# A change to a kernel

A Trainium2 kernel in Tile. Each change is traced through the code before it is run; then its result is given, and at the end why.

## The inputs

From the reference program:

~~~python
D_MODEL = 2048
BATCH = 1
SEQ = 1024
DEPTH = 1
DEC_BATCH = 8
DEC_SEQ = 8
PAST_LEN = 8192
PAGE_SIZE = 128
W_A = D_MODEL // 2
GROUP_A = 16
N_GROUPS_A = W_A // GROUP_A
P_STATE = 64
W_B = D_MODEL // 2
N_HEADS_B = 4
DK_B = W_B // 2 // N_HEADS_B
DV_B = W_B // N_HEADS_B
GATE_RANK = 16
GATE_TAU = 16.0
CHUNK = 16
EPS = 1e-6
IN_SPLITS = (W_A, W_A, N_HEADS_B * DK_B, N_HEADS_B * DK_B, W_B, W_B, GATE_RANK, D_MODEL, D_MODEL)
SPLIT_POINTS = tuple(int(s) for s in np.cumsum(IN_SPLITS)[:-1])
IN_COLS = int(sum(IN_SPLITS))
kernel_name = "hybrid_s5_gla_adaln_step"
_first_inputs = setup_inputs
_narrow_inputs = setup_inputs
~~~

The reference program's inputs, by name, type and shape:

~~~text
x_prompt: float32 [1, 1024, 2048]
x_sample: float32 [8, 8, 2048]
c_prompt: float32 [1, 2048]
c_sample: float32 [8, 2048]
state_ssm_re: float32 [1, 8, 64, 64]
state_ssm_im: float32 [1, 8, 64, 64]
state_gla: float32 [1, 8, 4, 128, 256]
w_ada: float32 [1, 2048, 6144]
b_ada: float32 [1, 6144]
norm_gain: float32 [1, 2048]
w_in: float32 [1, 2048, 9232]
lambda_re: float32 [1, 64, 64]
lambda_im: float32 [1, 64, 64]
log_dt: float32 [1, 64]
ssm_b_re: float32 [1, 64, 64, 16]
ssm_b_im: float32 [1, 64, 64, 16]
ssm_c_re: float32 [1, 64, 16, 64]
ssm_c_im: float32 [1, 64, 16, 64]
d_skip: float32 [1, 1024]
w_glu: float32 [1, 1024, 1024]
b_glu: float32 [1, 1024]
w_gate_up: float32 [1, 16, 512]
b_gate: float32 [1, 512]
gla_norm_gain: float32 [1, 1024]
w_a_out: float32 [1, 1024, 2048]
w_b_out: float32 [1, 1024, 2048]
w_out: float32 [1, 2048, 2048]
final_norm_gain: float32 [2048]
~~~

## The kernel

This version passes the check below. Parts that the changes do not touch are left out, as marked.

~~~python
import math
from contextlib import ExitStack
import numpy as np
import concourse.bass as bass
import concourse.tile as tile
from concourse import mybir
from concourse.masks import make_identity
F32 = mybir.dt.float32
F32R = mybir.dt.float32r
U8 = mybir.dt.uint8
AF = mybir.ActivationFunctionType
ALU = mybir.AluOpType
PSUM = bass.MemoryType.PSUM
DRAM = bass.MemoryType.DRAM
P = 128
D = 2048
KT = D // P
NSEQ = 8
TS = 64
TP = 1024
T = TS + TP
CH = [(0, 320), (320, 384), (704, 384)]
FCH = [(0, 416), (416, 416), (832, 256)]
EPS = 1e-6
QK4 = 512
class Hybrid:
    def __init__(self, ctx, tc, a):
        self.ctx, self.tc, self.nc, self.a = ctx, tc, tc.nc, a
        self.steps = self.gates = iter(())
        self.ticks = (7,)
        self.bgq = tc.nc.sync
    def pool(self, name, bufs=1, space=None, ctx=None):
        kw = {} if space is None else {"space": space}
        return (ctx or self.ctx).enter_context(self.tc.tile_pool(name=name, bufs=bufs, **kw))
    def wsplit(self, src, pool=None):
        nc = self.nc
        self.nraw = getattr(self, "nraw", 0) + 1
        if pool is None or self.nraw % 2:
            raw = self.wp.tile([P, QK4], F32, tag="wraw", name="wraw", bufs=2)
        else:
            raw = pool.tile([P, QK4], F32, tag="wraw", name="wraw3", bufs=2)
        nc.sync.dma_start(raw, src)
        hi = self.wp.tile([P, QK4], F32R, tag="whi", name="whi", bufs=6)
        nc.scalar.activation(hi, raw, AF.Copy)
        lo = self.wp.tile([P, QK4], F32R, tag="wlo", name="wlo", bufs=6)
        nc.vector.tensor_tensor(lo, raw, hi.bitcast(F32), ALU.subtract)
        return hi, lo
    def wload(self, w, j, nk):
        return [self.wsplit(w[j][:, q * QK4:(q + 1) * QK4]) for q in range(nk // 4)]
    def mm3(self, ps, wq, act, k, sl, start, stop):
        nc = self.nc
        hi, lo = wq[k // 4]
        c = slice((k % 4) * P, (k % 4 + 1) * P)
        ah, al = act[k]
        nc.tensor.matmul(ps, hi[:, c], ah[:, sl], start=start, stop=False)
        nc.tensor.matmul(ps, hi[:, c], al[:, sl], start=False, stop=False)
        nc.tensor.matmul(ps, lo[:, c], ah[:, sl], start=False, stop=stop)
    def product(self, w, js, act, evict, kouter=False):
        nk = len(act)
        if kouter:
            for _ in self.product_k(w, js, act, nk, evict):
                pass
            return
        for j in js:
            wq = self.wload(w, j, nk)
            for c, (t0, n) in enumerate(CH):
                ps = self.psum(True)
                for k in range(nk):
                    self.mm3(ps[:, :n], wq, act, k, slice(t0, t0 + n), k == 0, k == nk - 1)
                    if k in self.ticks:
                        next(self.steps, None)
                evict(j, c, t0, n, ps)
                next(self.steps, None)
                next(self.gates, None)
    def product_k(self, w, js, act, nk, evict):
        if len(js) == 2:
            banks = [self.psum(i < 3) for i in range(6)]
            parts = [[(banks[3 * i + c][:, :n], t0, n) for c, (t0, n) in enumerate(CH)] for i in range(2)]
            shared = []
        else:
            banks = [self.psum(i < 4) for i in range(7)]
            parts = [[(banks[0][:, :384], 0, 384), (banks[1][:, :384], 384, 384), (banks[2][:, :320], 768, 320)]]
            parts += [[(banks[2 * i + 3], 0, 512), (banks[2 * i + 4][:, :448], 512, 448), (banks[i][:, 384:], 960, 128)] for i in range(2)]
            shared = banks[:2]
        if shared:
            zf = self.wp.tile([P, QK4], F32, tag="wraw", name="zf", bufs=2)
            self.nc.vector.memset(zf, 0.0)
            z = self.wp.tile([P, QK4], F32R, tag="whi", name="z", bufs=6)
            self.nc.scalar.activation(z, zf, AF.Copy)
            for b in shared:
                self.nc.tensor.matmul(b, z[:, :P], z, start=True, stop=False)
        for k0 in range(0, nk, 2):
            q = k0 // 4
            if k0 % 4 == 0:
                wq = [{q: self.wsplit(w[j][:, q * QK4:(q + 1) * QK4])} for j in js]
            yield
            for k in range(k0, k0 + 2):
                for i in range(len(js)):
                    for c, (ps, t0, n) in enumerate(parts[i]):
                        joint = bool(shared) and (i == 0 and c < 2 or i > 0 and c == 2)
                        self.mm3(ps, wq[i], act, k, slice(t0, t0 + n), k == 0 and not joint, k == nk - 1 and not (joint and i == 0))
        for i, j in enumerate(js):
            for c, (ps, t0, n) in enumerate(parts[i]):
                evict(j, c, t0, n, ps)
    def psum(self, main):
        if main:
            return self.pmm.tile([P, 512], F32, tag="mm", name="mm")
        return self.pbg.tile([P, 512], F32, tag="bg", name="bg")
    def rsqrt(self, out, v, tmp):
        nc = self.nc
        nc.scalar.activation(tmp, v, AF.Sqrt, bias=self.eps)
        nc.vector.reciprocal(out, tmp)
        self.newton(out, v, tmp)
    def newton(self, out, v, tmp):
        nc = self.nc
        nc.vector.tensor_tensor(tmp, out, out, ALU.mult)
        nc.vector.scalar_tensor_tensor(tmp, v, EPS, tmp, ALU.add, ALU.mult)
        nc.vector.tensor_scalar(tmp, tmp, -0.5, 1.5, ALU.mult, ALU.add)
        nc.vector.tensor_tensor(out, out, tmp, ALU.mult)
    def setup(self):
        nc, a = self.nc, self.a
        self.cp = self.pool("const")
        self.wp = self.pool("weights")
        self.ap = self.pool("acts")
        self.ep = self.pool("evict")
        self.dp = self.pool("scratch", space=DRAM)
        self.pmm = self.pool("pmm", bufs=4, space=PSUM)
        self.pbg = self.pool("pbg", bufs=4, space=PSUM)
        cp = self.cp
        self.eps = cp.tile([P, 1], F32, name="eps")
        nc.vector.memset(self.eps, EPS)
        self.ident = cp.tile([P, P], F32, name="ident")
        make_identity(nc, self.ident)
        self.eye = cp.tile([P, 32], F32, name="eye")
        nc.vector.tensor_tensor(self.eye, self.ident[:, 0:32], self.ident[:, 32:64], ALU.add)
        nc.vector.tensor_tensor(self.eye, self.eye, self.ident[:, 64:96], ALU.add)
        nc.vector.tensor_tensor(self.eye, self.eye, self.ident[:, 96:128], ALU.add)
        self.ones_d = cp.tile([P, P], F32, name="ones_d")
        nc.vector.memset(self.ones_d, 1.0 / D)
    def act(self, dt, name):
        return self.ap.tile([P, T], dt, tag="act", name=name, bufs=32)
    def ada_inputs(self):
        nc, a, cp = self.nc, self.a, self.cp
        ctile = self.wp.tile([P, QK4], F32, tag="wraw", name="ctile", bufs=2)[:, :KT * 9]
        nc.sync.dma_start(ctile, a["cT"])
        cs = self.wp.tile([P, QK4], F32, tag="wraw", name="cs", bufs=2)[:, :KT * 9]
        nc.scalar.activation(cs, ctile, AF.Silu)
        cv = cs.rearrange("p (k r) -> p k r", r=9)
        self.c32 = cp.tile([P, KT, 32], F32, name="c32")
        nc.vector.memset(self.c32, 0.0)
        nc.vector.tensor_copy(self.c32[:, :, 0:9], cv)
        self.b_ada = cp.tile([P, 48], F32, name="b_ada")
        nc.sync.dma_start(self.b_ada, a["b_ada"])
        self.mod = cp.tile([P, 48, 9], F32, name="mod")
    def ada_chunk(self, j, ps):
        nc, a = self.nc, self.a
        for k in range(0, KT, 4):
            pair = j % 8
            r = 7 - k // 4 - j // 8 * 4
            if (r + 1) * self.RAWN[pair] // 8 == r * self.RAWN[pair] // 8:
                raw = self.act(F32, "adaraw")[:, :1024]
            else:
                raw = self.adap.tile([P, 1024], F32, tag="raw", name="adaraw2", bufs=7)
            nc.sync.dma_start(raw, a["w_ada"][j][:, k * 256:(k + 4) * 256])
            self.ada_mm(ps, k, raw, 4)
        self.ada_out(j, ps)
    def ada_mm(self, ps, k0, raw, n):
        for k in range(k0, k0 + n):
            i = 32 * (k % 4)
            self.nc.tensor.matmul(ps[i:i + 32, :256], self.c32[:, k, :], raw[:, (k - k0) * 256:(k - k0 + 1) * 256],
                                  start=k < 4, stop=k >= KT - 4, tile_position=(0, i))
    def ada_out(self, j, ps):
        nc = self.nc
        m = self.wp.tile([P, 512], F32, tag="wlo", name="m", bufs=6)[:, :256]
        nc.scalar.activation(m, ps[:, :256], AF.Copy)
        for i in range(2):
            nc.tensor.transpose(ps[:, i * P:(i + 1) * P], m[:, i * P:(i + 1) * P], self.ident)
        mod = self.mod[:, 2 * j:2 * j + 2, :]
        nc.vector.tensor_reduce(mod, ps[:, :256].rearrange("p (i g r) -> p i r g", i=2, g=4)[:, :, 0:9, :], mybir.AxisListType.X, ALU.add)
        nc.vector.tensor_tensor(mod, mod, self.b_ada[:, 2 * j:2 * j + 2].unsqueeze(2).broadcast_to([P, 2, 9]), ALU.add)
    def norm_in(self):
        nc, a = self.nc, self.a
        self.x = []
        ones_32 = self.adap.tile([P, P], F32, name="ones_32")
# ... lines 185 to 197 left out
        self.rs = self.rp.tile([P, T], F32, tag="rs", name="rs")
        tmp = self.act(F32, "rt")
        for c, (t0, n) in enumerate(CH):
            part = self.ep.tile([P, 416], F32, tag="ev", name="part", bufs=3)
# ... lines 202 to 205 left out
        nc.scalar.activation(self.rs, tmp, AF.Exp, scale=-0.5)
        for c, (t0, n) in enumerate(CH):
            self.newton(self.rs[:, t0:t0 + n], pss[c][:, :n], tmp[:, t0:t0 + n])
    def modulate(self, k):
# ... lines 210 to 212 left out
        A = ep.tile([P, 9], F32, tag="modA", name="modA", bufs=2)
        nc.vector.tensor_scalar(A, self.mod[:, 16 + k, :], 1.0, gain, ALU.add, ALU.mult)
        B = self.mod[:, k, 8:9]
# ... lines 216 to 223 left out
        hi, lo = self.act(F32R, "hh"), self.act(F32R, "hl")
# ... lines 225 to 229 left out
    NPAR = 37
    RAWN = (7, 0, 2, 3, 4, 4, 5, 6)
    def s5_setup(self):
        nc, a = self.nc, self.a
        V = nc.vector
        self.s5par = self.dp.tile([P, 64, self.NPAR], F32, name="s5par")
        self.kd = [self.dp.tile([P, 240], F32, name=f"kd{u}") for u in range(16)]
        self.sgn = self.cp.tile([P, 2], F32, name="sgn")
# ... lines 238 to 242 left out
        with ExitStack() as ctx:
            sp = self.pool("s5setup", ctx=ctx)
            n = [0]
            def new(m):
                n[0] += 1
                return sp.tile([P, m * 64], F32, tag=f"s{n[0]}", name=f"s{n[0]}")
# ... lines 249 to 252 left out
            zero = sp.tile([P, 112], F32, name="zero")
# ... lines 254 to 258 left out
            MAGIC = 1.5 * 2.0 ** 23
            e1, e2, e3 = new(2), new(2), new(2)
            ei = sp.tile([P, 128], mybir.dt.int32, name="ei")
# ... lines 262 to 326 left out
            par = sp.tile([P, 64, self.NPAR], F32, name="par")
# ... lines 328 to 364 left out
    def s5_load(self, u):
        nc, a, sp = self.nc, self.a, self.sp
        self.par = sp.tile([P, 4, self.NPAR], F32, tag="par", name="par", bufs=2)
        nc.gpsimd.dma_start(self.par, self.s5par[:, 4 * u:4 * u + 4, :])
        self.bc = sp.tile([P, 4, 4, 16], F32, tag="bc", name="bc")
        nc.gpsimd.dma_start(self.bc, a["s5bc"][u])
    def s5_tables_a(self, u):
        nc, a, sp = self.nc, self.a, self.sp
        V = nc.vector
        mul, add, sub = ALU.mult, ALU.add, ALU.subtract
        par, bc = self.par, self.bc
        bn, bs, cn, cs = (bc[:, i] for i in range(4))
        def col(i):
            return par[:, :, i:i + 1].broadcast_to([P, 4, 16])
        bb32 = sp.tile([P, 4, 32], F32, tag="bb", name="bb")
        V.memset(bb32[:, :, 16:32], 0.0)
        bb = bb32[:, :, 0:16]
        bw = sp.tile([P, 4, 16], F32, tag="bw", name="bw")
        bt = sp.tile([P, 576], F32, tag="w1", name="bt", bufs=2)[:, :64].rearrange("p (g h) -> p g h", h=16)
# ... lines 384 to 390 left out
        def outer(out, pr, pi, n, x, y, op):
            sh = [P, 4, n, 16]
            t = sp.tile([P, 576], F32, tag="w1", name="w1", bufs=2)[:, :64 * n].rearrange("p (g t h) -> p g t h", g=4, h=16)
            V.tensor_tensor(out, pr.unsqueeze(3).broadcast_to(sh), x.unsqueeze(2).broadcast_to(sh), mul)
            V.tensor_tensor(t, pi.unsqueeze(3).broadcast_to(sh), y.unsqueeze(2).broadcast_to(sh), mul)
            V.tensor_tensor(out, out, t, op)
        bm = sp.tile([P, 4, 8, 16], F32, tag="w1", name="bm", bufs=2)
        outer(bm, par[:, :, 0:8][:, :, ::-1], par[:, :, 9:17][:, :, ::-1], 8, bb, bw, add)
        ca = sp.tile([P, 4, 9, 16], F32, tag="ca", name="ca", bufs=2)
        outer(ca, par[:, :, 0:9], par[:, :, 9:18], 9, cn, cs, sub)
        return par, bb32, bm, ca
    def s5_tables_b(self, u, tables):
        nc, a, sp = self.nc, self.a, self.sp
        V = nc.vector
        mul, add, sub = ALU.mult, ALU.add, ALU.subtract
        par, bb32, bm, ca = tables
        ps = self.psum(False)
        for g in range(4):
            nc.tensor.transpose(ps[:, g * P:(g + 1) * P], bm[:, g].rearrange("p t h -> p (t h)"), self.ident)
        bmT = sp.tile([P, 4, P], F32, tag="bmT", name="bmT")
# ... lines 411 to 415 left out
        kk = sp.tile([P, P], F32, tag="w1", name="kk", bufs=2)
# ... lines 417 to 420 left out
        tm = sp.tile([P, 4, P], F32, tag="tm", name="tm")
        for s in range(8):
            nc.gpsimd.dma_start(tm[16 * s:16 * s + 16], kd[0:16, :, 16 * (7 - s):16 * (7 - s) + P])
        rot = sp.tile([P, 2, 4, P], F32, tag="rot", name="rot")
        V.memset(rot[:, 0, :, 0:1], 1.0)
        V.memset(rot[:, 1, :, 0:1], 0.0)
        for j in range(7):
            m = 1 << j
            t = sp.tile([P, 576], F32, tag="w1", name="rt", bufs=2)[:, :8 * m].rearrange("p (r g c) -> p r g c", r=2, g=4)
# ... lines 430 to 437 left out
    def s5_inputs(self, u):
        nc, a, sp = self.nc, self.a, self.sp
        U = sp.tile([P, 4, 136], F32, tag="U", name="U", bufs=2)
        for g in range(4):
            r = (u % 2) * 64 + 16 * g
            self.bgq.dma_start(U[:, g, :], self.uscr[u // 2][r:r + 16].rearrange("h s c -> s h c"))
        s0 = sp.tile([P, 2, 4, 8], F32, tag="s0", name="s0")
        self.bgq.dma_start(s0, a["s5s0"][u])
        return U, s0
    def s5_unit_a(self, u, tables, inputs):
        nc, a, sp = self.nc, self.a, self.sp
        V = nc.vector
        mul, add, sub = ALU.mult, ALU.add, ALU.subtract
        par, bmT, ca, tm, rot = tables
        U, s0 = inputs
        X = sp.tile([P, 4, 137], F32, tag="X", name="X")
# ... lines 454 to 460 left out
        fin = sp.tile([P, 4, 9], F32, tag="fin", name="fin")
        ft = sp.tile([P, 4, 8], F32, tag="ft", name="ft")
# ... lines 463 to 469 left out
        def swapped():
            xs = sp.tile([P, 4, 136], F32, tag="xs", name="xs")[:, :, 0:P]
            self.bgq.dma_start(xs[0:64], z[64:128])
            self.bgq.dma_start(xs[64:128], z[0:64])
            return xs
# ... lines 475 to 489 left out
    def s5_unit_b(self, u, tables, inputs, Z):
# ... lines 491 to 493 left out
        y = sp.tile([P, 4, 136], F32, tag="xs", name="y")
        for h in range(2):
            ps = self.psum(False)
            for g in range(2):
                o = ps[:, g * 136:(g + 1) * 136]
                G = 2 * h + g
# ... lines 500 to 503 left out
    def s5_run(self):
# ... lines 505 to 513 left out
        for u in range(16):
            if u < 15:
                self.s5_load(u + 1)
            Z = self.s5_unit_a(u, tabs, x)
# ... lines 518 to 529 left out
    def evict_u(self, j, c, t0, n, ps):
        nc = self.nc
        if c == 0:
            self.ut = self.rp.tile([P, 8, 136], F32, tag="rs", name="ut")
        nc.scalar.activation(self.ut[:, :, t0 // 8:(t0 + n) // 8], ps[:, :n].rearrange("p (c s) -> p s c", s=8), AF.Copy)
        if c == len(CH) - 1:
            nc.scalar.dma_start(self.uscr[j], self.ut)
    def glr(self, h):
        nc, a = self.nc, self.a
        wg = self.wp.tile([P, QK4], F32, tag="wraw", name="wg", bufs=2)
        nc.sync.dma_start(wg[:, :256], a["w_glr"])
        w2 = self.wp.tile([P, KT, 32], F32R, tag="whi", name="wg2", bufs=6)
# ... lines 542 to 544 left out
        self.ga = self.dp.tile([96, T], F32, name="ga")
        for t0, n in CH:
# ... lines 547 to 550 left out
            e = self.ep.tile([P, 416], F32R, tag="ev", name="ev", bufs=3)
# ... lines 552 to 556 left out
    def evict_to(self, dst, scale=1.0):
        nc = self.nc
        def ev(j, c, t0, n, ps):
            e = self.ep.tile([P, 416], F32, tag="ev", name="ev", bufs=3)
            nc.scalar.activation(e[:, :n], ps[:, :n], AF.Copy, scale=scale)
            nc.scalar.dma_start(dst[j][:, t0:t0 + n], e[:, :n])
        return ev
    def evict_silu(self, dst):
        nc = self.nc
        def ev(j, c, t0, n, ps):
            e = self.ep.tile([P, 416], F32, tag="ev", name="ev", bufs=3)
            nc.scalar.activation(e[:, :n], ps[:, :n], AF.Sigmoid)
            nc.vector.tensor_tensor(e[:, :n], e[:, :n], ps[:, :n], ALU.mult)
            nc.scalar.dma_start(dst[j][:, t0:t0 + n], e[:, :n])
        return ev
    def evict_v(self, j0):
        nc = self.nc
        def ev(j, c, t0, n, ps):
            hd, half = (j - j0) // 2, (j - j0) % 2
            e = self.ep.tile([P, 416], F32, tag="ev", name="ev", bufs=3)
            nc.scalar.activation(e[:, :n], ps[:, :n], AF.Copy)
            pt = self.psum(False)
            blocks = [(0, 64), (64, 128), (192, 128)] if t0 == 0 else [(i * P, P) for i in range(3)]
            for i, (b0, bn) in enumerate(blocks):
                nc.tensor.transpose(pt[:bn, i * P:(i + 1) * P], e[:, b0:b0 + bn], self.ident)
            o = self.ep.tile([P, 416], F32, tag="ev", name="evt", bufs=3)
            first = 1 if t0 == 0 else 0
            b = (t0 + 64) // P
            if first:
                pt2 = self.psum(False)
                er = self.ep.tile([P, 416], F32, tag="ev", name="er", bufs=3)
                nc.scalar.activation(er[:, :256].rearrange("p (b r t) -> p b r t", r=4, t=8),
                                     ps[:, :TS].rearrange("p (b t) -> p b t", t=8).unsqueeze(2).broadcast_to([P, 8, 4, 8]), AF.Copy)
                for i in range(2):
                    nc.tensor.transpose(pt2[:, i * P:(i + 1) * P], er[:, i * P:(i + 1) * P], self.ident)
                o2 = self.ep.tile([P, 416], F32, tag="ev", name="ev2", bufs=3)[:, :256]
                nc.scalar.activation(o2, pt2[:, :256], AF.Copy)
                nc.scalar.dma_start(self.vrep[hd][:, :, half * P:(half + 1) * P], o2.rearrange("p (a c) -> p a c", a=2))
                nc.scalar.activation(o[:64, 0:P], pt[:64, 0:P], AF.Copy)
                nc.scalar.dma_start(self.vscr[hd][0, :64, half * P:(half + 1) * P], o[:64, 0:P])
            nc.scalar.activation(o[:, first * P:384], pt[:, first * P:384], AF.Copy)
            nc.scalar.dma_start(
                self.vscr[hd][b + first:b + 3, :, half * P:(half + 1) * P].rearrange("b p c -> p b c"),
                o[:, first * P:384].rearrange("p (b c) -> p b c", c=P))
        return ev
    def gla_pool(self, ctx):
        nc, a = self.nc, self.a
        self.gp = gp = self.pool("gla", ctx=ctx)
        self.masks = gp.tile([P, 5, 16], U8, name="masks")
        t = gp.tile([P, 512], F32, tag="on", name="maskf", bufs=2)[:, :5 * 16].rearrange("p (m t) -> p m t", t=16)
        self.bgq.dma_start(t, a["masks"])
        nc.vector.tensor_copy(self.masks, t)
        self.ones_h = gp.tile([P, P], F32, name="ones_h")
        nc.vector.memset(self.ones_h, 1.0 / 256)
        self.one1 = gp.tile([P, 1], F32, name="one1")
        nc.vector.memset(self.one1, 1.0)
        self.bg = gp.tile([P, 4], F32, name="bg")
        self.bgq.dma_start(self.bg, a["b_gate"])
        self.parts = gp.tile([P, 4], F32, name="parts")
        self.bgq.dma_start(self.parts, a["parts"])
        self.wgu = gp.tile([96, 512], F32R, name="wgu")
        wg = gp.tile([P, 512], F32, tag="on", name="wgraw", bufs=2)[:96]
# ... lines 619 to 621 left out
        self.rst = gp.tile([P, 64], F32, name="rst")
        nc.vector.memset(self.rst, 1.0)
        nc.vector.memset(self.rst.rearrange("p (b t) -> p b t", t=8)[:, :, 0:1], 0.0)
    def gla_load(self, hd, t0, n):
        nc, a, gp = self.nc, self.a, self.gp
        def new(tag, shape):
            return gp.tile(shape, F32, tag=tag, name=tag, bufs=2)
# ... lines 629 to 634 left out
        if n == 64:
            nc.vector.memset(qt[:, TS:TS + 32], 0.0)
            vi = self.gs.tile([64, 256], F32, tag="vi", name="vi")
# ... lines 638 to 645 left out
    def gla_run(self):
        units = [(hd, 0, 64) for hd in range(4)] + [(hd, 64 + 256 * i, 256) for i in range(4) for hd in range(4)]
        unit = lambda i: self.gla_unit(*units[i], self.nxt, units[i + 1] if i + 1 < len(units) else None)
        V = self.nc.vector
        with ExitStack() as ctx:
            self.gs = self.pool("samples", ctx=ctx)
            self.sc = self.gs.tile([64, 1, 64], F32, name="scs")
# ... lines 653 to 658 left out
        with ExitStack() as ctx:
            pp = self.pool("prompt", ctx=ctx)
            self.S = [pp.tile([P, 256], F32, name=f"St{h}") for h in range(4)]
            self.sc = pp.tile([P, 2, P], F32, name="scp")
# ... lines 663 to 666 left out
    def gla_unit(self, hd, t0, n, inputs, following):
        nc, a, gp = self.nc, self.a, self.gp
        V = nc.vector
        mul, add, sub = ALU.mult, ALU.add, ALU.subtract
# ... lines 671 to 677 left out
        def new(tag, w=256, bufs=1):
            return gp.tile([P, w], F32, tag=tag, name=tag, bufs=bufs)
        pg = self.psum(False)
        gr = gp.tile([96, 256], F32R, tag="gr", name="gr")[:, :n]
        nc.scalar.activation(gr, gt, AF.Copy)
        nc.tensor.matmul(pg[:, :n], self.wgu[:, hd * P:(hd + 1) * P], gr, start=True, stop=True)
        bias = self.bg[:, hd:hd + 1]
        t1, b = new("t1")[:, :n], new("b")[:, :n]
        nc.scalar.activation(t1, pg[:, :n], AF.Abs, bias=bias)
        nc.scalar.activation(t1, t1, AF.Exp, scale=-1.0)
        nc.scalar.activation(t1, t1, AF.Ln, bias=self.one1)
# ... lines 689 to 698 left out
        blk = lambda x, w: x.rearrange("p (b t) -> p b t", t=w)
        G = rows // 32
        sc = self.sc
        scd = new("scd", 64)[:rows, :ncs * 32].rearrange("p (c t) -> p c t", c=ncs)
        ps = self.psum(False)
# ... lines 704 to 714 left out
        def decays(m):
            w = 2 * m
            d, g = new("d", bufs=2)[:, :n], new("g", bufs=2)[:, :n]
            V.tensor_tensor(blk(d, w), blk(b, w), blk(b, w)[:, :, m - 1:m].broadcast_to([P, n // w, w]), sub)
            nc.scalar.activation(blk(d, w)[:, :, 0:m], blk(d, w)[:, :, 0:m], AF.Exp, scale=-sc16)
            nc.scalar.activation(blk(d, w)[:, :, m:w], blk(d, w)[:, :, m:w], AF.Exp, scale=sc16)
            V.tensor_tensor(blk(g, w)[:, :, 0:m], blk(d, w)[:, :, 0:m], blk(k, w)[:, :, 0:m], mul)
            V.tensor_tensor(blk(g, w)[:, :, m:w], blk(d, w)[:, :, m:w], blk(q, w)[:, :, m:w], mul)
            return g
# ... lines 724 to 743 left out
        last = ()
# ... lines 745 to 754 left out
        nc.scalar.activation(eb, b, AF.Exp, scale=sc16)
        V.tensor_tensor(blk(kd, cl), blk(b, cl), blk(b, cl)[:, :, cl - 1:cl].broadcast_to([P, n // cl, cl]), sub)
        nc.scalar.activation(kd, kd, AF.Exp, scale=-sc16)
# ... lines 758 to 772 left out
        kT = gp.tile([P, 256], F32R if samp else F32, tag="kT", name="kT")
        nc.scalar.activation(kT, pt[:, :256], AF.Copy)
        if samp:
# ... lines 776 to 778 left out
            vr = self.gs.tile([P, 2, 256], F32R, tag="vr", name="vr")
# ... lines 780 to 823 left out
        else:
# ... lines 825 to 827 left out
            S = self.S[hd]
# ... lines 829 to 846 left out
        pm = self.psum(False)
        nc.tensor.matmul(pm[:, :n], self.ones_h, osq[:, :n], start=True, stop=True)
        rs, rt = new("rsn")[:, :n], new("t1")[:, :n]
# ... lines 850 to 853 left out
    def ada_gates(self):
        nc, a = self.nc, self.a
        for j in range(16, 24):
            ps = self.psum(False)
            for k in range(0, KT, 8):
                raw = self.gp2.tile([P, 2048], F32, tag="raw", name="gateraw", bufs=3)
                nc.sync.dma_start(raw, a["w_ada"][j][:, k * 256:(k + 8) * 256])
                yield
                self.ada_mm(ps, k, raw, 8)
            yield
            self.ada_out(j, ps)
    def split_act(self, x, on_act=False, engine=None):
        nc = self.nc
        hi, lo = self.act(F32R, "ahi"), self.act(F32R, "alo")
        if on_act:
            nc.scalar.activation(hi, x, AF.Copy)
        else:
            nc.vector.tensor_copy(hi, x)
        (engine or nc.vector).tensor_tensor(lo, x, hi.bitcast(F32), ALU.subtract)
        return hi, lo
    def stage(self, name):
        return self.p2.tile([P, T], F32, tag="st", name=name, bufs=7)
    def gelu_y(self, i):
        nc = self.nc
        y = self.stage("yt")
        yv = y.rearrange("p (s c) -> p s c", s=8)
        for uu in range(2):
            for g in range(4):
                r = uu * 64 + g * 16
                nc.gpsimd.dma_start(yv[r:r + 16], self.yscr[2 * i + uu][:, g, :].rearrange("(t h) c -> h t c", h=16))
        g = self.stage("g")
        nc.scalar.activation(g.rearrange("p (c s) -> p c s", s=8), y.rearrange("p (s c) -> p c s", s=8), AF.Gelu_apprx_tanh)
        return self.split_act(g)
    def branch_a(self):
        nc, a = self.nc, self.a
        V = nc.vector
        g = [self.gelu_y(i) for i in range(8)]
        acts = []
        st = {}
        def ev(j, c, t0, n, ps):
            if c == 0:
                st["x"], st["z"] = self.stage("ax"), self.stage("az")
                nc.gpsimd.dma_start(st["z"], self.zas[j])
                V.tensor_tensor(st["x"], g[j][0].bitcast(F32), g[j][1].bitcast(F32), ALU.add)
                st["s"] = self.stage("as")
            s = st["s"][:, t0:t0 + n]
            nc.scalar.activation(s, ps[:, :n], AF.Sigmoid, bias=self.b_glu[:, j:j + 1])
            if c == len(CH) - 1:
                V.tensor_tensor(st["x"], st["x"], st["s"], ALU.mult)
                V.tensor_tensor(st["x"], st["x"], st["z"], ALU.mult)
                acts.append(self.split_act(st["x"]))
# ... lines 905 to 907 left out
    def branch_b(self, i):
        nc = self.nc
        x, z = self.stage("bx"), self.stage("bz")
        nc.gpsimd.dma_start(x, self.oscr[i // 2][:, i % 2, :])
        nc.gpsimd.dma_start(z, self.zbs[i])
        nc.vector.scalar_tensor_tensor(x, x, self.hgain[:, i:i + 1], z, ALU.mult, ALU.mult)
        return self.split_act(x, True)
    def merge(self, aa):
        nc, a = self.nc, self.a
        V = nc.vector
        M = {}
        def gated(m, keep):
            st = {}
            def ev(j, c, t0, n, ps):
                if c == 0:
                    st["m"] = self.stage("m")
                    nc.gpsimd.dma_start(st["m"], m[j])
                    nc.scalar.activation(st["m"], st["m"], AF.Sigmoid)
                mm = st["m"][:, t0:t0 + n]
                V.tensor_tensor(mm, mm, ps[:, :n], ALU.mult)
                if keep:
                    M[j] = st["m"]
                elif c == len(CH) - 1:
                    V.tensor_tensor(mm := st["m"], mm, M.pop(j), ALU.add)
                    nc.gpsimd.dma_start(self.mscr[j], mm)
            return ev
        ea, eb = gated(self.mas, True), gated(self.mbs, False)
        self.product(a["w_a_out"], range(0, 3), aa, ea)
        bb = [self.branch_b(i) for i in range(8)]
# ... lines 937 to 940 left out
    def final(self):
        nc, a = self.nc, self.a
        V = nc.vector
        mul, add = ALU.mult, ALU.add
        mg = []
        ev_tile = lambda name: self.ep.tile([P, 416], F32, tag="ev", name=name, bufs=3)
        for t0, n in FCH:
            sl = slice(t0, t0 + n)
            first, last = t0 == 0, t0 == FCH[-1][0]
            ys = []
            acc = None
            def ev(j, ps):
                nonlocal acc
                x = ev_tile("xr")[:, :n]
                nc.gpsimd.dma_start(x, a["xT"][j][:, sl])
                if j % 2 == 0:
                    ys.append(p3.tile([P, 2, 416], F32, tag="y", name="y", bufs=8)[:, :, :n])
                y = ys[-1][:, j % 2, :]
                p0 = 0
                if first:
                    p0 = TS
                    yv = y[:, :TS].rearrange("p (b t) -> p b t", t=8)
                    V.tensor_tensor(yv, ps[:, :TS].rearrange("p (b t) -> p b t", t=8),
                                    self.mod[:, 32 + j, 0:8].unsqueeze(2).broadcast_to([P, 8, 8]), mul)
                    V.tensor_tensor(y[:, :TS], y[:, :TS], x[:, :TS], add)
                V.scalar_tensor_tensor(y[:, p0:], ps[:, p0:n], self.mod[:, 32 + j, 8:9], x[:, p0:], mul, add)
                if j == 0:
                    acc = p3.tile([P, 416], F32, tag="acc", name="acc")[:, :n]
                    nc.scalar.activation(acc, y, AF.Square)
                else:
                    nc.scalar.activation(x, y, AF.Square)
                    V.tensor_tensor(acc, acc, x, add)
                nc.scalar.activation(y, y, AF.Copy, scale=self.fgain[:, j:j + 1])
            groups = [range(0, 6), range(6, 9)] if first else []
            groups += [[j] for j in range(9 if first else 0, 16)]
            for js in groups:
                start = first and js[0] == 0
                ps = [self.psum(i < 3) for i in range(len(js))]
                for q in range(KT // 4):
                    if start:
                        for k in range(4 * q, 4 * q + 4):
                            x = self.stage("mx")
                            nc.gpsimd.dma_start(x, self.mscr[k])
                            mg.append(self.split_act(x, True, nc.gpsimd if k % 3 == 1 else None))
                    wq = {j: self.wsplit(a["w_out"][j][:, q * QK4:(q + 1) * QK4], pool=None if start else p3) for j in js}
                    for k in range(4 * q, 4 * q + 4):
                        for i, j in enumerate(js):
                            self.mm3(ps[i][:, :n], {q: wq[j]}, mg, k, sl, k == 0, k == KT - 1)
                if start:
                    self.p2ctx.close()
                    p3 = self.pool("p3")
                for i, j in enumerate(js):
                    ev(j, ps[i])
            pm = self.psum(False)
            if last:
                m = n // P
                for i in range(m):
                    nc.tensor.matmul(pm[:, i:i + 1], acc[:, i * P:(i + 1) * P], self.ones_d[:, 0:1], start=True, stop=True)
                r = ev_tile("rs3")[:, :m]
                self.rsqrt(r, pm[:, :m], ev_tile("rt3")[:, :m])
                rs = self.psum(False)[:, :n]
                for i in range(m):
                    nc.tensor.matmul(rs[:, i * P:(i + 1) * P], r[:, i:i + 1].broadcast_to([P, P]), self.ident, start=True, stop=True)
                rc = ev_tile("rc3")[:, :n]
                nc.scalar.activation(rc, rs, AF.Copy)
            else:
                nc.tensor.matmul(pm[:, :n], self.ones_d, acc, start=True, stop=True)
                rs = rc = ev_tile("rs3")[:, :n]
                self.rsqrt(rs, pm[:, :n], ev_tile("rt3")[:, :n])
            for i in range(8):
                e, r = (nc.gpsimd, rc) if (i % 3 == 2 if last else i not in (0, 2)) else (V, rs)
                e.tensor_tensor(ys[i], ys[i], r.unsqueeze(1).broadcast_to([P, 2, n]), mul)
                (nc.sync if last or i % 2 == 0 else nc.gpsimd).dma_start(a["o_y"][2 * i:2 * i + 2, :, sl].rearrange("j p t -> p j t"), ys[i])
    def run(self):
        nc, a = self.nc, self.a
        dram = lambda shape, n: self.dp.tile(shape, F32, name=n)
        self.setup()
        for n, name, w in (("gain", "norm_gain", KT), ("fgain", "final_norm_gain", KT), ("hgain", "gla_norm_gain", 8), ("b_glu", "b_glu", 8)):
            setattr(self, n, self.cp.tile([P, w], F32, name=n))
            nc.sync.dma_start(getattr(self, n), a[name])
        self.dsk = self.cp.tile([P, 16], F32, name="dsk")
        nc.sync.dma_start(self.dsk, a["d_skip"])
        self.uscr = [dram([P, 8, 136], f"u{i}") for i in range(8)]
        self.yscr = [dram([P, 4, 136], f"y{i}") for i in range(16)]
        for n, m in (("zas", 8), ("zbs", 8), ("mas", 16), ("mbs", 16), ("mscr", 16), ("qscr", 4), ("kscr", 4)):
            setattr(self, n, [dram([P, T], f"{n}{i}") for i in range(m)])
        self.vscr = [dram([9, P, 256], f"v{i}") for i in range(4)]
# ... lines 1028 to 1030 left out
        rp = ExitStack()
        self.rp = self.pool("rs", ctx=rp)
        adap = ExitStack()
        self.adap = self.pool("ada", ctx=adap)
        self.norm_in()
        h = []
        w = a["w_in"]
        first = self.product_k(w, [0, 1, 2], h, KT, self.evict_u)
        ps = self.psum(False)
        next(first)
        for j in range(10):
            if j < 8:
                self.ada_chunk(j, ps or self.psum(False))
                self.ada_chunk(8 + j, self.psum(False))
                ps = None
# ... lines 1046 to 1049 left out
        for _ in first:
# ... lines 1051 to 1060 left out
        for _ in self.steps:
# ... lines 1062 to 1071 left out
        for _ in self.steps:
# ... lines 1073 to 1078 left out
        ev = self.evict_silu(rows(32, self.zbs))
        self.product(w, range(32, 38), h, ev)
        self.product(w, [38, 39], h, ev, kouter=True)
        for _ in self.gates:
            pass
        gates.close()
        self.p2ctx = ExitStack()
# ... lines 1086 to 1089 left out
def prep(i):
# ... lines 1091 to 1103 left out
    tiles = lambda w: w.reshape(w.shape[0] // P, P, w.shape[1] // P, P).transpose(2, 1, 0, 3).reshape(w.shape[1] // P, P, -1)
    g["w_in"] = tiles(wi72)
    hl = lambda re, im: np.concatenate([re, im], 0)
    lam = [np.tile(f[n][0].T, (2, 1)) for n in ("lambda_re", "lambda_im")]
    lam.append(np.tile(f["log_dt"][0][None], (P, 1)))
# ... lines 1109 to 1125 left out
    lo = np.stack([t % 32 // 8 == 2, t % 32 // 8 == 1], 1)
# ... lines 1127 to 1131 left out
OUTS = {"o_y": (KT, P, T), "o_s5": (16, P, 4, 9), "o_gla_p": (4, P, 256), "o_gla_s": (4, P, 8, 256)}
def finish(r):
    y = r["o_y"].reshape(D, T).T
    s5 = r["o_s5"].reshape(16, 2, 64, 4, 9).transpose(1, 4, 0, 3, 2).reshape(2, 9, 64, 64)
    c = np.ascontiguousarray
    return (c(y[TS:].reshape(1, TP, D)), c(y[:TS].reshape(8, 8, D)),
            c(s5[0, 8].reshape(1, 1, 64, 64)), c(s5[1, 8].reshape(1, 1, 64, 64)),
            c(r["o_gla_p"].reshape(1, 1, 4, P, 256)),
            c(s5[0, :8].reshape(1, 8, 64, 64)), c(s5[1, :8].reshape(1, 8, 64, 64)),
            c(r["o_gla_s"].transpose(2, 0, 1, 3).reshape(1, 8, 4, P, 256)))
def kernel(**inputs):
# ... lines 1143 to 1146 left out
    for name, v in prep(inputs).items():
        arrays[f"in_{name}_dram"] = v
        a[name] = nc.dram_tensor(f"in_{name}_dram", v.shape, mybir.dt.from_np(v.dtype), kind="ExternalInput").ap()
    for i, (name, shape) in enumerate(OUTS.items()):
        a[name] = nc.dram_tensor(f"out_{i}_dram", shape, F32, kind="ExternalOutput").ap()
# ... lines 1152 to 1157 left out
~~~

## The check

Each version is built for the chip and then run in the instruction-level simulator with its race detector on. The run must end, and the outputs must be finite and agree with the reference within bounds. A version can fail by a data race, a semaphore race, a deadlock, NaN or inf, wrong values, a read of memory that it has not written, or a refusal by the build. The simulator fills memory that was never written with NaN and refuses most reads of bytes that still belong to an earlier tile. Tile gives a tile its slot at its first write; tiles of one tag take their slots in the order in which the code first writes them, while other ready work may be reordered; a deadlock over slots is found when the kernel is built.

## Change 1, to the kernel above

~~~diff
--- before.py
+++ after.py
@@ -20,7 +20,8 @@
 TP = 1024
 T = TS + TP
 CH = [(0, 320), (320, 384), (704, 384)]
-FCH = [(0, 416), (416, 416), (832, 256)]
+SH = 384
+FT = T - 2 * SH
 EPS = 1e-6
 QK4 = 512
 class Hybrid:
@@ -38,7 +39,7 @@
         if pool is None or self.nraw % 2:
             raw = self.wp.tile([P, QK4], F32, tag="wraw", name="wraw", bufs=2)
         else:
-            raw = pool.tile([P, QK4], F32, tag="wraw", name="wraw3", bufs=2)
+            raw = pool.tile([P, QK4], F32, tag="wraw", name="wraw3", bufs=8)
         nc.sync.dma_start(raw, src)
         hi = self.wp.tile([P, QK4], F32R, tag="whi", name="whi", bufs=6)
         nc.scalar.activation(hi, raw, AF.Copy)
@@ -108,7 +109,7 @@
         return self.pbg.tile([P, 512], F32, tag="bg", name="bg")
     def rsqrt(self, out, v, tmp):
         nc = self.nc
-        nc.scalar.activation(tmp, v, AF.Sqrt, bias=self.eps)
+        nc.scalar.activation(tmp, v, AF.Sqrt, bias=self.eps[:v.shape[0]])
         nc.vector.reciprocal(out, tmp)
         self.newton(out, v, tmp)
     def newton(self, out, v, tmp):
@@ -938,79 +939,200 @@
         for j in range(3, 16):
             self.product(a["w_a_out"], [j], aa, ea)
             self.product(a["w_b_out"], [j], bb, eb)
+    SWEEPS = (("a11", "11"), ("a12", "21"), ("s1", "t1"), ("s2", "t2"), ("s3", "t3"), ("a22", "t4"), ("s4", "22"))
+    def left(self, w, an, pair, q, scr, raws):
+        nc = self.nc
+        j1, j2 = pair
+        def load(src):
+            raw = raws()
+            nc.sync.dma_start(raw, src)
+            return raw
+        blk = lambda j, k: load(w[j][:, (2 * k + q) * QK4:(2 * k + q + 1) * QK4])
+        def both(x, y, op):
+            nc.gpsimd.tensor_tensor(x, x, y, op)
+            return x
+        if an == "a11":
+            x = blk(j1, 0)
+        elif an == "a12":
+            x = blk(j1, 1)
+        elif an == "a22":
+            x = blk(j2, 1)
+        elif an == "s1":
+            x = both(blk(j2, 0), blk(j2, 1), ALU.add)
+            nc.gpsimd.dma_start(scr[0][:, q, :], x)
+        elif an == "s2":
+            x = both(load(scr[0][:, q, :]), blk(j1, 0), ALU.subtract)
+            nc.gpsimd.dma_start(scr[1][:, q, :], x)
+        elif an == "s3":
+            x = both(blk(j1, 0), blk(j2, 0), ALU.subtract)
+        else:
+            x = both(blk(j1, 1), load(scr[1][:, q, :]), ALU.subtract)
+        hi = self.wp.tile([P, QK4], F32R, tag="whi", name="whi", bufs=6)
+        nc.scalar.activation(hi, x, AF.Copy)
+        lo = self.wp.tile([P, QK4], F32R, tag="wlo", name="wlo", bufs=6)
+        nc.vector.tensor_tensor(lo, x, hi.bitcast(F32), ALU.subtract)
+        return hi, lo
+    def right(self, b, k, o, new):
+        nc = self.nc
+        sub = lambda out, x, y: nc.gpsimd.tensor_tensor(out, x, y, ALU.subtract)
+        def ld(i, h):
+            x = new()
+            nc.gpsimd.dma_start(x, self.mscr[8 * i + k][:, h * SH:(h + 1) * SH])
+            return x
+        if b in ("11", "21", "22"):
+            x = ld(int(b[0]) - 1, int(b[1]) - 1)
+        elif b == "t3":
+            x = ld(1, 1)
+            sub(x, x, ld(0, 1))
+        else:
+            x = ld(0, 1)
+            sub(x, x, ld(0, 0))
+            if b != "t1":
+                sub(x, ld(1, 1), x)
+            if b == "t4":
+                sub(x, x, ld(1, 0))
+        self.split_beside(o, x, SH)
+    def split_beside(self, o, x, n):
+        self.nc.scalar.activation(o[:, :n], x, AF.Copy)
+        self.nc.vector.tensor_tensor(o[:, n:2 * n], x, o[:, :n].bitcast(F32), ALU.subtract)
     def final(self):
         nc, a = self.nc, self.a
         V = nc.vector
-        mul, add = ALU.mult, ALU.add
-        mg = []
+        mul, add, sub = ALU.mult, ALU.add, ALU.subtract
         ev_tile = lambda name: self.ep.tile([P, 416], F32, tag="ev", name=name, bufs=3)
-        for t0, n in FCH:
-            sl = slice(t0, t0 + n)
-            first, last = t0 == 0, t0 == FCH[-1][0]
-            ys = []
-            acc = None
-            def ev(j, ps):
-                nonlocal acc
-                x = ev_tile("xr")[:, :n]
-                nc.gpsimd.dma_start(x, a["xT"][j][:, sl])
-                if j % 2 == 0:
-                    ys.append(p3.tile([P, 2, 416], F32, tag="y", name="y", bufs=8)[:, :, :n])
-                y = ys[-1][:, j % 2, :]
-                p0 = 0
-                if first:
-                    p0 = TS
-                    yv = y[:, :TS].rearrange("p (b t) -> p b t", t=8)
-                    V.tensor_tensor(yv, ps[:, :TS].rearrange("p (b t) -> p b t", t=8),
-                                    self.mod[:, 32 + j, 0:8].unsqueeze(2).broadcast_to([P, 8, 8]), mul)
-                    V.tensor_tensor(y[:, :TS], y[:, :TS], x[:, :TS], add)
-                V.scalar_tensor_tensor(y[:, p0:], ps[:, p0:n], self.mod[:, 32 + j, 8:9], x[:, p0:], mul, add)
+        w = a["w_out"]
+        ops = [self.act(F32R, "op") for _ in range(16)]
+        Y = [self.act(F32, "y") for _ in range(16)]
+        sets = [ops[:8], ops[8:]]
+        pairs = [(j, j + 1) for j in range(0, 16, 2)]
+        sscr = [[self.dp.tile([P, 2, QK4], F32, name=f"ws{p}_{i}") for i in range(2)] for p in range(8)]
+        acc = [None, None]
+        def residual(j, t0, n, c, ps, out=None):
+            x = ev_tile("xr")[:, :n]
+            nc.gpsimd.dma_start(x, a["xT"][j][:, t0:t0 + n])
+            p0 = 0
+            if t0 == 0:
+                p0 = TS
+                cv = c[:, :TS].rearrange("p (b t) -> p b t", t=8)
+                V.tensor_tensor(cv, cv, self.mod[:, 32 + j, 0:8].unsqueeze(2).broadcast_to([P, 8, 8]), mul)
+                V.tensor_tensor(c[:, :TS], c[:, :TS], x[:, :TS], add)
+            y = c if out is None else out
+            V.scalar_tensor_tensor(y[:, p0:], c[:, p0:], self.mod[:, 32 + j, 8:9], x[:, p0:], mul, add)
+            return y, x
+        def fin(j, h, c):
+            y, x = residual(j, h * SH, SH, c, None)
+            if acc[h] is None:
+                acc[h] = p3.tile([P, SH], F32, tag=f"acc{h}", name="acc")
+                nc.scalar.activation(acc[h], y, AF.Square)
+            else:
+                nc.scalar.activation(x, y, AF.Square)
+                nc.gpsimd.tensor_tensor(acc[h], acc[h], x, add)
+            nc.scalar.activation(y, y, AF.Copy, scale=self.fgain[:, j:j + 1])
+        p3 = None
+        wraw = lambda: self.wp.tile([P, QK4], F32, tag="wraw", name="wraw", bufs=2)
+        def raws():
+            self.nraw += 1
+            if p3 is None or self.nraw % 5 == 0:
+                return wraw()
+            return p3.tile([P, QK4], F32, tag="wraw", name="wraw3", bufs=8)
+        opx = lambda: self.stage("mx")[:, :SH] if p3 is None else p3.tile([P, SH], F32, tag="opx", name="opx", bufs=4)
+        for k in range(8):
+            self.right("11", k, sets[0][k], opx)
+        for r, (an, bn) in enumerate(self.SWEEPS):
+            B = sets[r % 2]
+            for i, pair in enumerate(pairs):
+                ps = self.psum(True)[:, :SH]
+                for q in range(2):
+                    hi, lo = self.left(w, an, pair, q, sscr[i], raws)
+                    for k in range(4):
+                        c = slice(k * P, (k + 1) * P)
+                        bh, bl = B[4 * q + k][:, :SH], B[4 * q + k][:, SH:2 * SH]
+                        nc.tensor.matmul(ps, hi[:, c], bh, start=q + k == 0, stop=False)
+                        nc.tensor.matmul(ps, hi[:, c], bl, start=False, stop=False)
+                        nc.tensor.matmul(ps, lo[:, c], bh, start=False, stop=q + k == 4 and k == 3)
+                if r < 6:
+                    self.right(self.SWEEPS[r + 1][1], i, sets[(r + 1) % 2][i], opx)
+                    if r == 0 and i == 7:
+                        self.p2ctx.close()
+                        p3 = self.pool("p3")
+                else:
+                    x = opx()[:, :FT]
+                    nc.gpsimd.dma_start(x, self.mscr[i][:, 2 * SH:])
+                    self.split_beside(sets[1][i], x, FT)
+                y1, y2 = Y[pair[0]], Y[pair[1]]
+                c11, y, x, c22 = y1[:, :SH], y1[:, SH:2 * SH], y2[:, :SH], y2[:, SH:2 * SH]
+                if r == 0:
+                    nc.scalar.activation(x, ps, AF.Copy)
+                elif r == 1:
+                    V.tensor_tensor(c11, x, ps, add)
+                    fin(pair[0], 0, c11)
+                elif r == 2:
+                    V.tensor_tensor(y, x, ps, add)
+                elif r == 3:
+                    V.tensor_tensor(x, x, ps, add)
+                    V.tensor_tensor(y, y, ps, add)
+                elif r == 4:
+                    V.tensor_tensor(x, x, ps, add)
+                    V.tensor_tensor(c22, y, ps, add)
+                    fin(pair[1], 1, c22)
+                elif r == 5:
+                    V.tensor_tensor(x, x, ps, sub)
+                    fin(pair[1], 0, x)
+                else:
+                    V.tensor_tensor(y, y, ps, add)
+                    fin(pair[0], 1, y)
+        n, t0 = FT, 2 * SH
+        mg = [(o[:, :n], o[:, n:2 * n]) for o in sets[1] + sets[0]]
+        facc = p3.tile([P, n], F32, tag="facc", name="facc")
+        for j0 in [0] + list(range(4, 16)):
+            js = range(0, 4) if j0 == 0 else [j0]
+            ps = [self.psum(True) for j in js]
+            for q in range(4):
+                if j0 == 0 and q == 2:
+                    for k in range(8):
+                        x = opx()[:, :n]
+                        nc.gpsimd.dma_start(x, self.mscr[8 + k][:, t0:])
+                        self.split_beside(sets[0][k], x, n)
+                wq = {j: self.wsplit(w[j][:, q * QK4:(q + 1) * QK4], pool=p3) for j in js}
+                for k in range(4 * q, 4 * q + 4):
+                    for i, j in enumerate(js):
+                        self.mm3(ps[i][:, :n], {q: wq[j]}, mg, k, slice(0, n), k == 0, k == KT - 1)
+            for i, j in enumerate(js):
+                y, x = residual(j, t0, n, ps[i][:, :n], Y[j][:, t0:])
                 if j == 0:
-                    acc = p3.tile([P, 416], F32, tag="acc", name="acc")[:, :n]
-                    nc.scalar.activation(acc, y, AF.Square)
+                    nc.scalar.activation(facc, y, AF.Square)
                 else:
                     nc.scalar.activation(x, y, AF.Square)
-                    V.tensor_tensor(acc, acc, x, add)
+                    V.tensor_tensor(facc, facc, x, add)
                 nc.scalar.activation(y, y, AF.Copy, scale=self.fgain[:, j:j + 1])
-            groups = [range(0, 6), range(6, 9)] if first else []
-            groups += [[j] for j in range(9 if first else 0, 16)]
-            for js in groups:
-                start = first and js[0] == 0
-                ps = [self.psum(i < 3) for i in range(len(js))]
-                for q in range(KT // 4):
-                    if start:
-                        for k in range(4 * q, 4 * q + 4):
-                            x = self.stage("mx")
-                            nc.gpsimd.dma_start(x, self.mscr[k])
-                            mg.append(self.split_act(x, True, nc.gpsimd if k % 3 == 1 else None))
-                    wq = {j: self.wsplit(a["w_out"][j][:, q * QK4:(q + 1) * QK4], pool=None if start else p3) for j in js}
-                    for k in range(4 * q, 4 * q + 4):
-                        for i, j in enumerate(js):
-                            self.mm3(ps[i][:, :n], {q: wq[j]}, mg, k, sl, k == 0, k == KT - 1)
-                if start:
-                    self.p2ctx.close()
-                    p3 = self.pool("p3")
-                for i, j in enumerate(js):
-                    ev(j, ps[i])
-            pm = self.psum(False)
-            if last:
-                m = n // P
-                for i in range(m):
-                    nc.tensor.matmul(pm[:, i:i + 1], acc[:, i * P:(i + 1) * P], self.ones_d[:, 0:1], start=True, stop=True)
-                r = ev_tile("rs3")[:, :m]
-                self.rsqrt(r, pm[:, :m], ev_tile("rt3")[:, :m])
-                rs = self.psum(False)[:, :n]
-                for i in range(m):
-                    nc.tensor.matmul(rs[:, i * P:(i + 1) * P], r[:, i:i + 1].broadcast_to([P, P]), self.ident, start=True, stop=True)
-                rc = ev_tile("rc3")[:, :n]
-                nc.scalar.activation(rc, rs, AF.Copy)
+            if j0 == 0:
+                rs = p3.tile([P, 2 * SH], F32, tag="rs", name="rs")
+                for h in range(2):
+                    pm = self.psum(False)[:, :SH]
+                    nc.tensor.matmul(pm, self.ones_d, acc[h], start=True, stop=True)
+                    self.rsqrt(rs[:, h * SH:(h + 1) * SH], pm, ev_tile("rt3")[:, :SH])
             else:
-                nc.tensor.matmul(pm[:, :n], self.ones_d, acc, start=True, stop=True)
-                rs = rc = ev_tile("rs3")[:, :n]
-                self.rsqrt(rs, pm[:, :n], ev_tile("rt3")[:, :n])
-            for i in range(8):
-                e, r = (nc.gpsimd, rc) if (i % 3 == 2 if last else i not in (0, 2)) else (V, rs)
-                e.tensor_tensor(ys[i], ys[i], r.unsqueeze(1).broadcast_to([P, 2, n]), mul)
-                (nc.sync if last or i % 2 == 0 else nc.gpsimd).dma_start(a["o_y"][2 * i:2 * i + 2, :, sl].rearrange("j p t -> p j t"), ys[i])
+                for j in [j0 - 4] if j0 < 12 else [2 * j0 - 16, 2 * j0 - 15]:
+                    e = nc.gpsimd if j % 3 else V
+                    e.tensor_tensor(Y[j][:, :t0], Y[j][:, :t0], rs, mul)
+                    nc.gpsimd.dma_start(a["o_y"][j][:, :t0], Y[j][:, :t0])
+        pm = self.psum(False)
+        tiles = [(0, P), (P, P), (2 * P, n - 2 * P)]
+        for i, (o, m) in enumerate(tiles):
+            nc.tensor.matmul(pm[:m, i:i + 1], facc[:, o:o + m], self.ones_d[:, 0:1], start=True, stop=True)
+        r = ev_tile("rs3")
+        V.memset(r[:, :3], 1.0)
+        for c, m in ((slice(0, 2), P), (slice(2, 3), n - 2 * P)):
+            self.rsqrt(r[:m, c], pm[:m, c], ev_tile("rt3")[:m, c])
+        rs = self.psum(False)[:, :n]
+        for i, (o, m) in enumerate(tiles):
+            nc.tensor.matmul(rs[:, o:o + m], r[:m, i:i + 1].broadcast_to([m, P]), self.ident[:m, :m], start=True, stop=True)
+        rc = ev_tile("rc3")[:, :n]
+        nc.scalar.activation(rc, rs, AF.Copy)
+        for j in range(16):
+            e, r = (nc.gpsimd, rc) if j % 3 == 2 else (V, rs)
+            e.tensor_tensor(Y[j][:, t0:], Y[j][:, t0:], r, mul)
+            nc.sync.dma_start(a["o_y"][j][:, t0:], Y[j][:, t0:])
     def run(self):
         nc, a = self.nc, self.a
         dram = lambda shape, n: self.dp.tile(shape, F32, name=n)
~~~

### Trace

1. The diff, hunk by hunk.
 - Constants: `FCH` goes; `SH = 384` and `FT = T - 2 * SH` = 1088 - 768 = 320 come in.
 - `wsplit`: the `wraw` tag in the passed pool goes from 2 to 8 slots of 2048 bytes.
 - `rsqrt`: the bias becomes `self.eps[:v.shape[0]]`.
 - New `SWEEPS`, `left`, `right`, `split_beside`: weight combinations in `wraw`/`whi`/`wlo`, scratch `scr` in DRAM, operands in `ops`.
 - `final` rewritten: 16 `op` and 16 `y` tiles of tag `act` (32 slots), seven sweeps over columns 0..767, then a plain tail over 768..1087. Tags `opx`, `acc0`, `acc1`, `facc`, `rs` appear in `p3`.

2. Does the seven-product algebra close? The operands are S1 = A21+A22, S2 = S1-A11, S3 = A11-A21, S4 = A12-S2; T1 = B12-B11, T2 = B22-T1, T3 = B22-B12, T4 = T2-B21. For "t2", `sub(x, ld(1, 1), x)` gives B22-T1. For "t4", the following `sub(x, x, ld(1, 0))` takes off B21. For "s4", `both(blk(j1, 1), load(scr[1]...), ALU.subtract)` gives A12-S2.
 - r=0: x = P(A11,B11).
 - r=1: c11 = x + P(A12,B21), which is C11.
 - r=2: y = x + P(S1,T1).
 - r=3: x and y both gain P(S2,T2).
 - r=4: x gains P(S3,T3); c22 = y + P(S3,T3), which is C22.
 - r=5: x loses P(A22,T4), which is C21.
 - r=6: y gains P(S4,B22), which is C12.
 These are the correct four blocks.

3. Indices of the operands. `blk(j, k)` takes columns `(2k+q)*512`: k=0 covers input tiles 0..7 and k=1 covers 8..15. `right` reads `mscr[8*i+k]`, the matching half. For q=1, k=3 the operand is `B[7]`, with `stop` true only at `q + k == 4 and k == 3`; `start` is true only at q=k=0. The accumulation has one start, as the Trainium skill's PSUM page requires of a group, and 384 columns fit in one bank of 512.

4. Double buffering of `sets`. In sweep 0, `B = sets[0]` and unit i writes `sets[1][i]`. In sweep 1 the roles swap, and the write to `sets[0][i]` waits for sweep 0's matmuls through the tracked tile. A middle trip, r=3, reads `sets[1]` and writes `sets[0]`. At r=6 `B = sets[0]`, and the tail operand goes to `sets[1][i]` in columns 0..639. The tail's `mg` is `sets[1] + sets[0]`, with `sets[0]` filled at q==2 before k=8 is read. No operand is read under the wrong name.

5. Can the slots deadlock? `right("t4")` holds x and draws three more `opx` tiles, four in all, against `bufs=4`; in sweep 0 `right("21")` holds one of seven `st` tiles. `left("s1")` holds two raws. In sweep 0, `a11` needs only one of two `wraw`. The `act` tag has exactly 16 + 16 tiles for 32 slots, after the branch operands have been consumed. No circular wait appears. The omitted parts of `merge` and `run` are not needed for this.

6. Space of `p3`: wraw 8*2048 = 16384; opx 4*1536 = 6144; two acc tiles 3072; facc 1280; rs 3072; total 29952 bytes. The replaced set was 2*2048 + 8*3328 + 1664 = 32384 bytes. It shrinks, so this closes.

7. DRAM scratch. `ws{p}_0` is written with both q slices at r=2 and read at r=3; `ws{p}_1` is written at r=3 and read at r=6. The writer is a gpsimd DMA, the reader a sync DMA. The DMA page of the Trainium skill says queues give no order, but these are pool tiles, whose accesses get generated waits.

8. Engine legality. The gpsimd operations touch `raw`, `opx`, `acc`, `x`, `Y`, `rs`, `rc`, all in SBUF. `rc` is a scalar-engine copy of PSUM `rs`, and `(nc.gpsimd, rc)` keeps gpsimd off PSUM. The tail norm has m = 128, 128, 64; `r[:64, 2:3]` is written by `rsqrt(r[:m, c]...)` with the eps slice of 64 partitions. Shapes agree.

9. Who writes each part of `Y`? Columns 0..383 and 384..767 of every `Y[j]` are written in the sweeps: first write of odd j at r=0, of even j at r=1. Columns 768..1087 must come from the tail. The call there is `y, x = residual(j, t0, n, ps[i][:, :n], Y[j][:, t0:])`. The signature is `def residual(j, t0, n, c, ps, out=None)`. Is the fifth argument the output?

10. Binding by position: j=j, t0=768, n=320, c=`ps[i][:, :n]`, ps=`Y[j][:, t0:]`, out=None. The body never uses `ps`. The line `y = c if out is None else out` then takes y = c, the PSUM slice. `fin` confirms the order: it passes `c, None`, so None lands in the unused `ps`.

11. Effects for j=0: `V.scalar_tensor_tensor(y[:, p0:], c[:, p0:], ...)` writes the result back into PSUM with p0=0. `nc.scalar.activation(facc, y, AF.Square)` reads it there. The scaling by `fgain` also goes back to PSUM. One PSUM input, an fp32 PSUM output: legal for these engines, so the build does not stop. The loop for j=1..15 does the same. `Y[j][:, 768:1088]` receives nothing.

12. Is there another writer before the first read? After the tail loop, the column-0..767 multiplications use `Y[j][:, :t0]` only. Then comes `e.tensor_tensor(Y[j][:, t0:], Y[j][:, t0:], r, mul)`, whose first input is the untouched region. The slot of tag `act` previously held branch operands 1088 columns wide, so those bytes still belong to an earlier tile. The check refuses such a read.

13. Weighing. The algebra, buffers, space and scratch order close. Step 10's argument slip is certain on every schedule: nothing in the printed code writes columns 768..1087 of any `Y[j]`. The sweeps run properly first, and the final multiply is where the fault is met, before any output value can be compared. The forecast is a refused read of bytes the `y` tiles never wrote.

Verdict before the run: it reads memory that it has not written, or goes out of bounds (chance of passing: 3 in 100).

### Result

The version read memory that it had not written, or went out of bounds.

~~~text
RuntimeError: Attempt to read data for sbuf tensor y_25025 (id: 2790) accessed memory that's potentially conflicting with
  - alo_22250 (line 142, 
~~~

## Trying a fix

Step 10 found this fault: `Y[j][:, t0:]` binds to the unused `ps`. The message is cut; it names `y_25025`, one of the `y` tiles, and `alo_22250`, a `split_act` tile of the same `act` tag. Dropping that parameter binds the slice to `out`.

~~~diff
--- before.py
+++ after.py
@@ -1008,5 +1008,5 @@
         sscr = [[self.dp.tile([P, 2, QK4], F32, name=f"ws{p}_{i}") for i in range(2)] for p in range(8)]
         acc = [None, None]
-        def residual(j, t0, n, c, ps, out=None):
+        def residual(j, t0, n, c, out=None):
             x = ev_tile("xr")[:, :n]
             nc.gpsimd.dma_start(x, a["xT"][j][:, t0:t0 + n])
@@ -1021,5 +1021,5 @@
             return y, x
         def fin(j, h, c):
-            y, x = residual(j, h * SH, SH, c, None)
+            y, x = residual(j, h * SH, SH, c)
             if acc[h] is None:
                 acc[h] = p3.tile([P, SH], F32, tag=f"acc{h}", name="acc")
~~~

The tail call now passes its slice as `out`, so `scalar_tensor_tensor` writes columns 768..1087 of every `Y[j]` before the square, the gain and the last multiply. The sweeps still work in place through `fin`. No tile or slot is added, and each of the tail's product banks `ps[i]` gets a single reader. The remaining risk is a value error in the sweeps that the refused read had hidden; the recounted algebra shows none. Chance of passing: 90 in 100.

The patched version passed the check.

The run confirms that the missing writer was the fault: with two lines changed the version passes, values included, though it was not run on a chip. The patch cures the fault, since the tail now fills the last columns of `Y[j]`. It adds no order and gives up no part of the change. The `fin` hunk was not tested alone; a None left there would bind harmlessly to `out`. The code shows no other call of `residual` to mend.

## Why change 1 failed

The deciding rule is that most reads of a reused slot's bytes before the new tile writes them are refused; it comes from the check's statement. Before the change, `ev` took its output from `ys[-1][:, j % 2, :]` and wrote every column of it, so no optional argument could be missed.

A chip would be harmed too, by the code (not run): the last 320 columns of `o_y` would be stale operand data times the norm factor.

The trace in hindsight. The forecast before the first run was right. Step 10 decided it, by binding the arguments by position; steps 11 and 12 followed the result and found no other writer before the last multiply. Step 13 is loose where it says that nothing printed writes columns 768..1087: the closing multiply writes them in place, but only after reading them. Step 12 misplaces the multiplications of columns 0..767: they stand in the `else` branch inside the tail loop, not after it; they still use `Y[j][:, :t0]` alone, so its conclusion holds. Recounted: FT is 1088 - 768 = 320; `p3` is 29952 bytes against 32384; "t4" draws four `opx` tiles of four; the tail norm has 128, 128 and 64 rows. Step 5, on slots, goes too far in saying that the omitted parts of `merge` and `run` are not needed: its release of the branch operands leans on them. The same sweeps, slots and scratch stand in the patched version, which settles those doubts for the check; it settles nothing about a chip.

To carry over. When a rewrite adds a helper with an optional output argument, bind each call's arguments by position, and check that every column range of a newly reused slot has a writer before its first read.
